# A change to a kernel

A Trainium2 kernel in raw Bass. Each change is traced through the code before it is run; then its result is given, and at the end why.

## The inputs

From the reference program:

~~~python
D_MODEL = 1024
BATCH = 1
SEQ = 128
DEPTH = 1
DEC_BATCH = 1
DEC_SEQ = 256
PAST_LEN = 128
GRID_W = 64
D_GROUP = 512
N_MIXERS = 3
D_MIX = N_MIXERS * D_GROUP
LRU_BLOCKS = 8
LRU_BLOCK = D_GROUP // LRU_BLOCKS
CONV_W = 4
CONV_PAD = (2, 1)
LRU_C = 8.0
HG_HEADS = 4
HG_DK = D_GROUP // HG_HEADS
HG_DV = D_GROUP // HG_HEADS
HG_CHUNK = 16
ML_HEADS = 4
ML_DH = D_GROUP // ML_HEADS
ML_CHUNK = 64
N_EXPERTS = 16
N_GROUPS = 4
EXPERTS_PER_GROUP = N_EXPERTS // N_GROUPS
TOP_K = 2
D_FF = 512
ALPHA = (2.0 * DEPTH) ** 0.25
BETA = (8.0 * DEPTH) ** -0.25
EPS = 1e-5
NEG = -1e30
TINY = 1e-30
IN_COLS = (D_GROUP,) * 11 + (4 * ML_HEADS,)
D_IN = sum(IN_COLS)
IN_SPLITS = tuple(sum(IN_COLS[:i + 1]) for i in range(len(IN_COLS) - 1))
ML_GATE_OFF = D_IN - 4 * ML_HEADS
kernel_name = 'hybrid_rglru_hgrn2_mlstm_moe_diffusion_step'
~~~

The reference program's inputs, by name, type and shape:

~~~text
x_prompt: float32 [1, 128, 1024]
x_sample: float32 [1, 256, 1024]
state_lru_h: float32 [1, 1, 2, 512]
state_hgrn_S: float32 [1, 1, 2, 4, 128, 128]
state_mlstm_C: float32 [1, 1, 2, 4, 128, 128]
state_mlstm_n: float32 [1, 1, 2, 4, 128]
state_mlstm_m: float32 [1, 1, 2, 4]
c: float32 [1, 1024]
c_ctx: float32 [1024]
w_ada: float32 [1, 1024, 6144]
b_ada: float32 [1, 6144]
w_in: float32 [1, 1024, 5648]
b_in: float32 [1, 5648]
conv_w: float32 [1, 4, 512]
conv_b: float32 [1, 512]
lru_wa: float32 [1, 2, 8, 64, 64]
lru_ba: float32 [1, 2, 512]
lru_wx: float32 [1, 2, 8, 64, 64]
lru_bx: float32 [1, 2, 512]
lru_lam: float32 [1, 2, 512]
hg_lb: float32 [1, 2, 512]
hg_norm_g: float32 [1, 512]
ml_norm_g: float32 [1, 512]
w_out: float32 [1, 1536, 1024]
ln1_g: float32 [1, 1024]
ln1_b: float32 [1, 1024]
ln2_g: float32 [1, 1024]
ln2_b: float32 [1, 1024]
w_router: float32 [1024, 16]
b_router: float32 [16]
w_gate: float32 [1, 16, 1024, 512]
w_up: float32 [1, 16, 1024, 512]
w_down: float32 [1, 16, 512, 1024]
~~~

## The kernel

This version passes the check below. Parts that the changes do not touch are left out, as marked.

~~~python
from contextlib import ExitStack
import concourse.bass as bass
from concourse import mybir
F32 = mybir.dt.float32
F32R = mybir.dt.float32r
I32 = mybir.dt.int32
U8 = mybir.dt.uint8
ALU = mybir.AluOpType
ACT = mybir.ActivationFunctionType
AX = mybir.AxisListType
P = 128
D = 1024
KD = D // P
G = 512
C = G // P
SEQ = 128
LAT = 256
T = SEQ + LAT
NT = T // P
SPANS = [(0, SEQ), (SEQ, T)]
H = 4
NE = 16
NG = 4
NPAIR = NE // 2
D_IN = 11 * G + 16
GATE_OFF = 11 * G
ALPHA = 2.0 ** 0.25
EPS = 1e-5
TINY = 1e-30
BIG = 1e30
KSCALE = float(P) ** -0.5
U = C * T
LEVELS = 7
PIECE = 4096
NSLOT = 3
QUARTER = PIECE // 4
ROOM = T
GATE_NEXT = (8, 9, 14, 15)
WIN_ORDER = ["rx", "gq", "gff", "gfb", "mq", "mk", "rg", "gi", "mv", "go", "mo"]
BULK = ["gff", "gfb", "gq", "go", "mo"]
WIN_COL = {"rx": 0, "rg": 1, "gq": 2, "gff": 3, "gfb": 4, "gi": 5, "go": 6, "mq": 7, "mk": 8, "mv": 9, "mo": 10}
EARLY_ADA = (1, 3)
WOUT = [21, 22, 23]
FIRST_EXPERT = 24
TOP_BANK = 11
TOP_SCORES = 15
ZERO_AFTER = {3: 2, 4: 3, 5: 3, 6: 2, 7: 2}
A_BIN, A_ADA, A_CONVW, A_CONVB, A_HGG, A_MLG, A_ROWS = 0, 44, 92, 108, 112, 116, 120
B_BA, B_BX, B_LAM, B_LB, B_H0, B_N0, B_ROWS = 0, 8, 16, 24, 32, 40, 48
SH1, SC1, G1, SH2, SC2, G2 = range(6)
SEMS = (
    "c_in rows_in x_in pos_in consts_in masks_in masks_cast gate_w_in lru_w_in gi_bias_in mv_bias_in mini_in s0_in c0_in x2_in pos2_in ln_in out_h "
    "out_S out_C out_n out_m out_y z_ready lb_diff lb_exp lam_abs lam_exp z_taken silu_zeroed sel_ready pos_added cols_ready mod1_ready h_hi "
    "rx_conv sp_ready lru_zeroed gates_ready gates_taken lru_act lru_den lru_sqrt lru_done tok_taken rows_zeroed gate_rows gcol_zeroed gcol_in bulk ones_ready "
    "dve pool ident_blocks banks_cleared sco_top sco_full hg_start hg_scores hg_taken hg_level hg_final kb_T kb_T_sb s_fin s_fin_sb o_ready o_sq o_sum o_ln o_rstd o_T yh_done "
    "o_norm f_abs f_exp f_ln m_rows c_T c_cols bc_ready p_exp p_mask kT_ready ke_ready "
    "kT_sb cfin_ready cfin_sb w_ready si_ready qs_ready num_ready ml_scores floor_cols n0_ready h_done h_var h_ln h_rstd hn_ready hn_T ym_done "
    "mod2_ready mod_stored g_in yr_done yh_full t_taken y_ready ln_var ln_std h2_ready h2_T h2_T_sb logits_ready "
    "smax_ready sexp_ready mask_ready ranks_ready route_ready "
    "sg_ready act_ready act_T act_T_sb out_sb hi_ready lo_dve unit_used h_lo hg_hi hg_lo act_lo zero_tile in_zeroed dispatched xg_T "
    "picked_scaled ln2_var ln2_std out_tile"
).split()
def ada(n):
    return [("ada_row", n), ("ada_col", n)]
def schedule():
    steps = [("cond",), ("ada_row", 0), ("rows",)] + [("xT", 0, half) for half in range(2)] + [("ada_row", 2)]
    steps += [("xT", i, half) for i in range(1, NT) for half in range(2)]
    steps += [("ada_col", 0), ("ada_col", 2), ("h", 0), ("ada_row", 1), ("ada_row", 3), ("ada_col", 1), ("first",), ("ada_col", 3), ("h", 1)]
    u = {g: [("tok", g, q) if g in ("gi", "mv") else ("chan", g, q) for q in range(4)] for g in WIN_ORDER}
    rx, gq, gff, gfb, mq, mk, rg, gi, mv, go, mo = [u[g] for g in WIN_ORDER]
    steps += [rx[0], ("sp",), rx[1], ("conv", 0), rx[2], ("conv", 1), rx[3], ("conv", 2), ("gates",)]
    steps += [gq[0], ("conv", 3), ("rows1",), gq[1], ("rows_ln",), gq[2], ("lru_mm", 0, 0), ("rows2",), gq[3], ("lru_mm", 0, 1)]
    steps += [gff[0], ("cT",), ("lru_mm", 1, 0), gff[1], ("lru_mm", 1, 1), gff[2], ("lru_act", 0), ("lru_den", 0), gff[3], ("lru_act", 1), ("lru_den", 1)]
    steps += [gfb[0], ("lru_sqrt", 0), ("lru_sqrt", 1), ("lru_scan", 0), gfb[1], ("lru_mm", 2, 0), ("bulk", "gff"), ("lru_scan", 1), gfb[2],
              ("lru_mm", 2, 1), ("prep", 0, 0), ("prep", 0, 1), gfb[3], ("lru_mm", 3, 0), ("bulk", "gfb"), ("prep", 0, 2), ("prep", 0, 3)]
    steps += [mq[0], ("lru_mm", 3, 1), ("prep", 1, 0), ("prep", 1, 1), mq[1], ("bulk", "gq"), ("prep", 1, 2), ("prep", 1, 3), ("qfb",),
              ("lru_act", 2), ("diag",), mq[2], ("diag_take",), ("lru_den", 2), ("lru_act", 3), ("level", 0), mq[3], ("take", 0), ("scale", 0),
              ("lru_den", 3), ("lru_sqrt", 2), ("lru_sqrt", 3), mk[0], ("lru_scan", 2)]
    steps += [("level", 1), mk[1], ("take", 1), ("scale", 1), ("ada_row", 4), mk[2], ("lru_scan", 3), ("ada_col", 4)]
    steps += [("level", 2), mk[3], ("take", 2), ("scale", 2), ("mod", 4), rg[0]]
    steps += [("level", 3), rg[1], ("take", 3), ("scale", 3), ("yr", 0), rg[2], ("yr", 1)]
    steps += [("level", 4), ("ada_row", 5), rg[3], ("take", 4), ("scale", 4), ("ada_col", 5), ("yr", 2), gi[0]]
    steps += [("level", 5), gi[1], ("scale", 5), ("yr", 3), ("mod", 5), gi[2]]
    steps += [("level", 6), gi[3], ("scale", 6), ("tok_take", "gi"), ("take", 6), ("ada_row", 6), ("ada_col", 6), mv[0], ("mod", 6)]
    steps += [("level", 7), mv[1], ("fin_T", 0), ("scx",), mv[2], ("fin_mm", 0), ("fin_T", 1), mv[3], ("fin_mm", 1), ("tok_take", "mv")]
    steps += [("hg_out", 0), ("kT",), ("ada_row", 7), ("hg_out", 1), ("hg_out", 2), ("ada_col", 7), ("ada_row", 8), ("o_rstd",), ("ml_rows", 0),
              ("ml_scores", 0), ("ada_col", 8), ("mod", 7), go[0], ("mod", 8), ("o_norm",), ("ada_row", 9), ("ml_w", 0), ("hg_T",), ("ada_col", 9),
              ("yh",), ("mod", 9)]
    fill = [go[1], go[2], go[3], mo[0], mo[1], mo[2], mo[3]]
    for n in range(8):
        h, odd = n // 2, n % 2
        if n < 7:
            steps.append(("ml_rows", n + 1))
        if n < 2:
            steps.append(("ada_row", 10 + n))
        steps.append(("ml_cfin", n))
        if n < 7:
            steps += [("ml_scores", n + 1), fill[n], ("ml_w", n + 1)]
        if n < 2:
            steps += [("ada_col", 10 + n), ("mod", 10 + n)]
        if n == 3:
            steps += [("modT",), ("bulk", "go")]
        if n == 4:
            steps.append(("yh_gate",))
        if n == 7:
            steps.append(("bulk", "mo"))
        if odd and h:
            steps.append(("ml_norm", h - 1))
        steps.append(("ml_out", n))
        if odd and h:
            steps.append(("ml_T", h - 1))
        if h and not odd:
            steps.append(("ml_rstd", h - 1))
        steps.append(("ml_fin", n))
        if odd and h:
            steps.append(("ml_gate", h - 1))
    steps.append(("ml_rstd", H - 1))
    return steps
JOBS = schedule()
def piece_of(job):
    if job[0] == "ada_row":
        return None if job[1] in EARLY_ADA else ("ada", job[1])
    if job[0] in ("tok", "chan"):
        return ("win", job[1])
    return None
PIECES = []
UNIT = {}
for _job in JOBS:
    _p = piece_of(_job)
    if _p is not None and _p not in PIECES:
        PIECES.append(_p)
    if _p is not None and _p[0] == "win":
        UNIT[_job] = len(UNIT)
MIX_UNITS = len(UNIT)
BY_COLUMN = [_job[0] == "chan" for _job in UNIT]
UNIT_PIECE = [PIECES.index(piece_of(_job)) for _job in UNIT]
Z_READY, TAKEN, Z_BANK, BANK_FREE = {}, {}, {}, {}
Z_COUNT = ACT_COUNT = TOK_COUNT = 0
LAST_IN = {}
_bank, _banks = 0, 3
for _job in JOBS:
    if _job[0] == "hg_out":
        _banks = 2
    if _job[0] == "ml_T":
        Z_BANK[_job] = [_bank]
        BANK_FREE[_job] = [LAST_IN[_bank]]
        LAST_IN[_bank] = ("t_taken", _job[1] + 1)
        _bank = (_bank + 1) % _banks
    if _job[0] in ("cond", "rows", "xT", "ada_row", "ada_col", "chan", "gates", "modT") or _job[0] == "tok" and _job[2] == 0:
        _width = NT if _job[0] == "tok" else 1
        _key = _job[:2] if _width > 1 else _job
        _mine = [(_bank + _i) % _banks for _i in range(_width)]
        Z_BANK[_key] = _mine
        BANK_FREE[_key] = [LAST_IN[_b] for _b in _mine if _b in LAST_IN]
        Z_COUNT += _width
        Z_READY[_key] = Z_COUNT
        for _i, _b in enumerate(_mine):
            if _width > 1:
                TOK_COUNT += 1
                LAST_IN[_b] = ("tok_taken", TOK_COUNT)
            else:
# ... lines 162 to 166 left out
USED = []
MIX_USED = 0
for _job in UNIT:
    if _job[0] == "tok" and _job[2] < 3:
        MIX_USED += 1
        USED.append(("unit_used", MIX_USED))
    else:
        USED.append(("z_ready", Z_READY[_job[:2] if _job[0] == "tok" else _job]))
UNITS = list(UNIT)
MIX_DVE = MIX_UNITS
W_BLOCKS = [((0, 0, P, 0), (P, P, T, 1), (3 * P, 2 * P, T, 2)),
            ((0, 0, P, 0), (P, P, 2 * P, 1), (2 * P, P, T, 2))]
def down_at(last):
    return 8 if last else 10
def halves(ap, h):
    v = ap.rearrange("p (b x) -> p b x", x=2 * h)
    return v[:, :, 0:h], v[:, :, h:2 * h]
def build(nc, a, outs):
    with ExitStack() as ctx:
        def sb(name, shape, dt=F32):
            return ctx.enter_context(nc.sbuf_tensor(name, shape, dt))
        S = {n: ctx.enter_context(nc.semaphore(n)) for n in SEMS}
        ring_full = [ctx.enter_context(nc.semaphore(f"ring_full{n}")) for n in range(NSLOT)]
        ring2_full = [ctx.enter_context(nc.semaphore(f"ring2_full{n}")) for n in range(NSLOT)]
        early_in = [ctx.enter_context(nc.semaphore(f"early_in{n}")) for n in range(len(EARLY_ADA))]
        xg_full = [ctx.enter_context(nc.semaphore(f"xg_full{n}")) for n in range(2)]
        out_rows = [ctx.enter_context(nc.semaphore(f"out_rows{n}")) for n in range(2)]
        picked = [ctx.enter_context(nc.semaphore(f"picked{n}")) for n in range(NT)]
        slot_rows = nc.dram_tensor("slot_rows", [NE * ROOM, D], F32, kind="Internal").ap()
        mod_rows = nc.dram_tensor("mod_rows", [2 * 32, P], F32, kind="Internal").ap()
        slot_outs = nc.dram_tensor("slot_outs", [NE * ROOM, D], F32, kind="Internal").ap()
        base = (nc.sbuf_base + 31) // 32 * 32
        words = 53200
        ctx.enter_context(nc.sbuf_tensor("fence", [P, words], F32))
        def place(name, off, n, dt=F32):
            assert off + n <= words
            return nc.alloc_sbuf_tensor_at(name, [P, n], dt, offset=base + 4 * off)[:, :]
# ... lines 204 to 213 left out
        ps = ctx.enter_context(nc.psum_tensor("ps", [P, 8, 512], F32))
        at = [0]
        def carve(n):
            at[0] += n
            assert at[0] <= 912
            return small[:, at[0] - n:at[0]]
        arena_end = place("arena_end", 15 * U, NT * H * (P + 1))
        def unit(i, off=0, n=U):
            return arena[:, i * U + off:i * U + off + n]
# ... lines 223 to 254 left out
        HH, HL = [x.rearrange("p (k t) -> p k t", k=KD) for x in (h_hi, h_lo)]
# ... lines 256 to 260 left out
        RX, XC = unit(14), unit(7)
        R_, I_ = [[unit(u, off, 768) for u in (10, 13)] for off in (0, 768)]
        A_ = [unit(3, 0, 768), unit(14, 768, 768)]
        HB = [unit(14, 0, 768), unit(11, 0, 768)]
# ... lines 265 to 267 left out
        QFF, FF, FB = unit(4), unit(5), unit(6)
        QFB, KBF, KBB = unit(0), unit(1), unit(2)
        VH = unit(10).rearrange("p (i n) -> p i n", i=NT)
        S0 = unit(3, 0, 1024).rearrange("p (x e) -> p x e", x=8)
        SCO = unit(11).rearrange("p (i h t) -> p i h t", i=NT, h=H)
        SCX = unit(12, 0, 1024).rearrange("p (d h t) -> p d h t", d=2, h=H)
# ... lines 274 to 277 left out
        YR, YH, YM = unit(13), unit(14), unit(10)
        MQ, MK = unit(8), unit(9)
        MV = arena_end.rearrange("p (i h e) -> p i h e", i=NT, h=H)
        S_FIN = unit(6, 0, 1024).rearrange("p (x e) -> p x e", x=8)
        KB_T = unit(14, 1024, 512).rearrange("p (b s) -> p b s", b=4)
        O_SQ = unit(2).rearrange("p (i h e) -> p i h e", i=NT, h=H)
        O_N = unit(1).rearrange("p (i h e) -> p i h e", i=NT, h=H)
        HR = 36
        GI, GF = [unit(0, T * n, T)[0:HR, :] for n in range(2)]
        FE, BR = [unit(2, T * n, T)[0:HR, :] for n in range(2)]
        MR = unit(3, 1024, T)[0:HR, :]
        CR, NBM = GI, FE
        KTOK = unit(12, 1024, 512)
        C0 = unit(5, 0, 8 * (P + 1)).rearrange("p (x e) -> p x e", x=8)
        PW_ = unit(11, 0, 1024).rearrange("p (b x) -> p b x", b=2)
        WW = arena[:, 11 * U + 1024:11 * U + 2048].rearrange("p (b x) -> p b x", b=2)
        QS = unit(3, 0, 512).rearrange("p (b x) -> p b x", b=2)
        SI = unit(3, 512, 512).rearrange("p (b x) -> p b x", b=2)
        HS = unit(4, 0, 768).rearrange("p (b i e) -> p b i e", b=2, i=NT)
        HB_, HN = [unit(4, 768 + T * n, T).rearrange("p (i e) -> p i e", i=NT) for n in range(2)]
        GO, MO = unit(0), unit(2)
        mod_sb = unit(3, 1408, P)
        KE = unit(5, 1040, 256).rearrange("p (b x) -> p b x", b=2)
# ... lines 301 to 304 left out
        C_FIN = unit(7, 0, 1024).rearrange("p (x e) -> p x e", x=8)
        def moe(off, n):
            return arena[:, off:off + n]
# ... lines 308 to 316 left out
        def tok16(n):
            return moe(6144 + 48 * n, 48).rearrange("p (i e) -> p i e", i=NT)
# ... lines 319 to 331 left out
        HG = [[place(f"slot_tokens_{x}{b}", o_hg + 2048 * b + 1024 * j, 1024, F32R).rearrange("p (k j) -> p k j", k=KD)
               for j, x in enumerate(("hi", "lo"))] for b in range(2)]
        OUT = [place(f"expert_out{b}", o_hg + 4096 + 1024 * b, 1024) for b in range(2)]
        XG = [extra, moe(5120, 1024)]
        SG = moe(3072, 512)
        AC = moe(3584, 512)
        ACH, ACL = [place(f"expert_act_{x}", 4096 + 512 * j, 512, F32R).rearrange("p (k j) -> p k j", k=C)
                    for j, x in enumerate(("hi", "lo"))]
        PICK = moe(12288, 6 * D).rearrange("p (c i d) -> p c i d", c=2, i=NT)
        def expert_slot(j, b):
            return (ring2, ring)[b == 0][:, j if b else (FIRST_EXPERT + j) % NSLOT, :]
        def raw_unit(slot, q, by_column):
            if by_column:
                return ring[:, slot, :].rearrange("p (k n) -> p k n", k=KD)[:, :, q * P:(q + 1) * P]
            return ring[:, slot, q * QUARTER:(q + 1) * QUARTER]
        def part_unit(part, q, by_column):
            return part[:, q, :].rearrange("p (k n) -> p k n", k=KD) if by_column else part[:, q, :]
        def chunk(ap, c):
            return ap[:, c * T:(c + 1) * T]
        block = ctx.enter_context(nc.Block())
        @block.sync
        def _(sp):
            win_v = a["w_in"][0].rearrange("(k p) n -> p k n", p=P)
            ada_v = a["w_ada"][0].rearrange("(k p) n -> p k n", p=P)
            def piece(n, src, k):
                sp.dma_start(ring[:, n % NSLOT, :].rearrange("p (k n) -> p k n", k=k), src).then_inc(ring_full[n % NSLOT], 16)
            def slot_free(n):
                if n >= NSLOT:
                    what, old = PIECES[n - NSLOT]
                    if what == "ada":
                        sp.wait_ge(S["z_ready"], Z_READY[("ada_row", old)])
                    else:
                        sp.wait_ge(S["lo_dve"], max(u for u in range(MIX_UNITS) if UNIT_PIECE[u] == n - NSLOT) + 1)
            def early_piece(x):
                sp.dma_start(early[x], ada_v[:, :, EARLY_ADA[x] * G:(EARLY_ADA[x] + 1) * G]).then_inc(early_in[x], 16)
            zeroed = [0]
            for n, (what, name) in enumerate(PIECES):
# ... lines 369 to 371 left out
                else:
# ... lines 373 to 375 left out
                    piece(n, win_v[:, :, WIN_COL[name] * G:(WIN_COL[name] + 1) * G], KD)
                for _ in range(ZERO_AFTER.get(n, 0)):
                    if zeroed[0] == 0:
                        sp.wait_ge(S["zero_tile"], 1)
# ... lines 380 to 387 left out
            def expert_piece(e, j, b):
                src = a[names[j]][0][e].rearrange("a (k p) n -> p (a k) n", p=P)
                full = ring2_full[j] if b else ring_full[(FIRST_EXPERT + j) % NSLOT]
                sp.dma_start(expert_slot(j, b).rearrange("p (k n) -> p k n", k=C if j == 2 else KD), src).then_inc(full, 16)
            def slot_tokens(base, e, b):
                src = slot_rows[base * P:(base + NE) * P, :].rearrange("(e r) d -> e r d", r=P)[e]
                sp.dma_start(XG[b], src.rearrange("a r d -> r (a d)")).then_inc(xg_full[b], 16)
            def slot_results(base, e, b):
                dst = slot_outs[base * P:(base + NE) * P, :].rearrange("(e r) d -> e r d", r=P)[e]
                sp.dma_start(dst.rearrange("a r d -> r (a d)"), OUT[b]).then_inc(out_rows[b], 16)
            def first_experts(b):
                for j in range(3):
                    expert_piece(bass.ds(b, 1), j, b)
            def refill(base, e, b, stored):
                n = e + base
                sp.wait_ge(S["xg_T"], 2 * n + 2)
                slot_tokens(base, bass.ds(e + 2, 1), b)
                for j, count in ((0, 4), (1, 8)):
                    sp.wait_ge(S["lo_dve"], 12 * n + (MIX_DVE + count))
                    expert_piece(bass.ds(e + 2, 1), j, b)
                if stored:
                    sp.wait_ge(S["out_sb"], 2 * n)
                    slot_results(base, bass.ds(e - 1, 1), 1 - b)
                sp.wait_ge(S["lo_dve"], 12 * n + (MIX_DVE + 14))
                expert_piece(bass.ds(e + 2, 1), 2, b)
            def expert_pass(base):
                for b in range(2):
                    slot_tokens(base, bass.ds(b, 1), b)
                refill(base, 0, 0, False)
                refill(base, 1, 1, True)
                with sp.Fori(1, NPAIR - 1) as i:
                    for b in range(2):
                        refill(base, 2 * i + b, b, True)
                for e in (NE - 3, NE - 2, NE - 1):
                    sp.wait_ge(S["out_sb"], 2 * (base + e) + 2)
                    slot_results(base, bass.ds(e, 1), e % 2)
# ... lines 424 to 439 left out
        def _(pool):
# ... lines 441 to 454 left out
            pool.dma_start(m0_cols, a["state_mlstm_m"][0, 0].rearrange("d h -> (d h)").partition_broadcast(P)).then_inc(S["mini_in"], 16)
            pool.dma_start(gi_bias, a["b_in"][0, WIN_COL["gi"] * G:(WIN_COL["gi"] + 1) * G].partition_broadcast(P)).then_inc(S["gi_bias_in"], 16)
            for d in range(2):
                pool.memset(w_bd[d], 0.0).then_inc(S["lru_zeroed"], 1)
# ... lines 459 to 472 left out
            pool.wait_ge(S["lru_done"], C)
            pool.dma_start(mv_bias, a["b_in"][0, WIN_COL["mv"] * G:(WIN_COL["mv"] + 1) * G].partition_broadcast(P)).then_inc(S["mv_bias_in"], 16)
            pool.dma_start(S0, a["state_hgrn_S"][0, 0].rearrange("d h p e -> p (d h) e")).then_inc(S["s0_in"], 16)
            pool.dma_start(outs[2][0, 0].rearrange("d (c p) -> p d c", p=P), h_fin, allow_slow_non_contiguous=True).then_inc(S["out_h"], 16)
# ... lines 477 to 483 left out
            for n in range(8):
# ... lines 485 to 488 left out
                for part, nb in ((v[:, 0:2, :], 2), (v[:, 3:4, :], 1)):
                    ins = pool.affine_select(out=part, in_=part, compare_op=ALU.is_ge, fill=0.0, base=0,
                                             pattern=[[0, nb], [sgn, P]], channel_multiplier=-sgn)
                    ins.then_inc(S["p_mask"], 1)
            pool.wait_ge(S["cfin_sb"], 16)
            pool.dma_start(outs[4][0, 0].rearrange("d h p e -> p (d h) e"), C_FIN).then_inc(S["out_C"], 16)
            pool.dma_start(outs[5][0, 0].rearrange("d h p -> p (d h)"), n_fin, allow_slow_non_contiguous=True).then_inc(S["out_n"], 16)
            sem, value = TAKEN[("chan", "mo", C - 1)]
            pool.wait_ge(S[sem], value)
            pool.wait_ge(S["mod_stored"], 16)
            def modulation(dst, v):
                for s in range(2):
                    src = mod_rows[32 * s + 8 * v:32 * s + 8 * v + 8, :].rearrange("v p -> (v p)").partition_broadcast(P)
                    pool.dma_start(dst[:, s, :], src).then_inc(S["g_in"], 16)
# ... lines 503 to 526 left out
            def pick(rows):
                for i in range(NT):
                    for c in range(2):
                        pool.indirect_dma_start(PICK[:, c, i, :], None, slot_outs[0:rows, :],
                                                bass.IndirectOffsetOnAxis(row_i[:, NT * c + i:NT * c + i + 1], 0)).then_inc(picked[i], 16)
# ... lines 532 to 546 left out
        def _(act):
            done = {}
            def step(ins, name):
                done[name] = done.get(name, 0) + 1
                ins.then_inc(S[name], 1)
                act.wait_ge(S[name], done[name])
            def rows(dst, at_, src, n):
                act.dma_start(dst[at_:at_ + n, :], src).then_inc(S["rows_in"], 16)
# ... lines 555 to 567 left out
            bias_col = {g: A_BIN + 4 * WIN_COL[g] for g in WIN_COL}
            dst_of = {"rx": RX, "rg": YR, "gq": QFF, "gff": FF, "gfb": FB, "go": GO, "mq": MQ, "mk": MK, "mo": MO}
            rounded = [0]
            def hi_to(last):
                while rounded[0] <= min(last, MIX_UNITS - 1):
                    u = rounded[0]
                    p = UNIT_PIECE[u]
                    act.wait_ge(ring_full[p % NSLOT], 16 * (p // NSLOT + 1))
                    if u >= 4:
                        act.wait_ge(S[USED[u - 4][0]], USED[u - 4][1])
                    col = BY_COLUMN[u]
                    act.activation(part_unit(w_hi, u % 4, col), raw_unit(p % NSLOT, u % 4, col), ACT.Copy).then_inc(S["hi_ready"], 1)
                    rounded[0] += 1
            def head_rstd(h):
                act.wait_ge(S["h_var"], h + 1)
                act.activation(h_rstd, h_mv[:, :, 1], ACT.Ln, bias=eps).then_inc(S["h_ln"], 1)
                act.wait_ge(S["h_ln"], h + 1)
                act.activation(h_rstd, h_rstd, ACT.Exp, scale=-0.5).then_inc(S["h_rstd"], 1)
            for job in JOBS:
                kind = job[0]
# ... lines 588 to 601 left out
                elif kind == "xT":
# ... lines 603 to 606 left out
                    if (i, half) == (NT - 1, 1):
                        act.wait_ge(S["lb_diff"], 1)
                        act.activation(tiny_tmp[:, 0:8], tiny_tmp[:, 0:8], ACT.Exp).then_inc(S["lb_exp"], 1)
                        act.wait_ge(S["lam_abs"], 1)
                        act.activation(nsp, nsp, ACT.Exp, scale=-1.0).then_inc(S["lam_exp"], 1)
                elif kind == "ada_row":
                    act.wait_ge(S["z_ready"], Z_READY[job])
                    act.activation(ada_rows[:, job[1] // 2 % 2 if job[1] < 4 else job[1] % 2, :], bank, ACT.Identity).then_inc(S["z_taken"], 1)
                elif kind == "ada_col":
                    act.wait_ge(S["z_ready"], Z_READY[job])
                    act.activation(modc[:, 4 * job[1]:4 * job[1] + 4, :], bank[:, 0:8].rearrange("p (c s) -> p c s", s=2),
                                   ACT.Identity).then_inc(S["z_taken"], 1)
                elif kind == "h":
                    act.wait_ge(S["mod1_ready"], job[1] + 1)
                    for k in range(4 * job[1], 4 * job[1] + 4):
                        for s, (t0, t1) in enumerate(SPANS):
                            act.activation(HH[:, k, t0:t1], hT[:, k, t0:t1], ACT.Identity, bias=modc[:, k, s:s + 1],
                                           scale=sc1p[:, k, s:s + 1]).then_inc(S["h_hi"], 1)
                    if job[1] == 1:
                        hi_to(3)
# ... lines 627 to 638 left out
                elif kind == "chan":
                    _, g, c = job
                    bias = colsA[:, bias_col[g] + c:bias_col[g] + c + 1]
                    if g == "rg" and c == 0:
                        act.wait_ge(S["lru_done"], C)
                    act.wait_ge(S["z_ready"], Z_READY[job])
                    if g == "mk":
                        act.wait_ge(S["sp_ready"], 1)
                        act.activation(chunk(MK, c), bank[:, 0:T], ACT.Identity, bias=tiny_tmp[:, 28 + c:29 + c], scale=KSCALE).then_inc(S["z_taken"], 1)
                    else:
                        act.activation(chunk(dst_of[g], c), bank[:, 0:T], ACT.Gelu_apprx_tanh if g == "rg" else ACT.Identity, bias=bias).then_inc(S["z_taken"], 1)
                    hi_to(UNIT[job] + 4)
                elif kind == "lru_mm":
                    _, c, d = job
                    act.wait_ge(S["gates_ready"], 2 * c + d + 1)
# ... lines 654 to 658 left out
                    act.activation(I_[c % 2][:, d * T:(d + 1) * T], ps[:, 4, 0:T], ACT.Sigmoid,
                                   bias=colsB[:, B_BX + 4 * d + c:B_BX + 4 * d + c + 1]).then_inc(S["gates_taken"], 1)
                elif kind == "lru_act":
                    c = job[1]
                    r_, a_ = R_[c % 2], A_[c % 2]
# ... lines 664 to 666 left out
                    for d in range(2):
                        k = 4 * d + c
                        step(act.activation(a_[:, d * T:(d + 1) * T], r_[:, d * T:(d + 1) * T], ACT.Exp, scale=nsp[:, k:k + 1]), "lru_act")
                    for d in range(2):
                        k = 4 * d + c
                        step(act.activation(r_[:, d * T:(d + 1) * T], r_[:, d * T:(d + 1) * T], ACT.Tanh, scale=psp[:, k:k + 1]), "lru_act")
                    step(act.activation(HB[c % 2], a_, ACT.Square), "lru_act")
                elif kind == "lru_sqrt":
                    act.wait_ge(S["lru_den"], job[1] + 1)
                    act.activation(R_[job[1] % 2], R_[job[1] % 2], ACT.Sqrt).then_inc(S["lru_sqrt"], 1)
                elif kind == "bulk":
                    g = job[1]
                    whole = dst_of[g]
                    sem, value = TAKEN[("chan", g, C - 1)]
                    act.wait_ge(S[sem], value)
                    act.activation(whole, whole, ACT.Silu if g in ("gq", "go") else ACT.Sigmoid).then_inc(S["bulk"], 1)
                elif kind == "modT":
                    act.wait_ge(S["z_ready"], Z_READY[job])
                    act.activation(mod_sb[0:64, :], bank[0:64, 0:P], ACT.Identity).then_inc(S["z_taken"], 1)
                    sem, value = TAKEN[job]
                    act.wait_ge(S[sem], value)
                    act.dma_start(mod_rows, mod_sb[0:64, :]).then_inc(S["mod_stored"], 16)
                elif kind == "take" and job[1] == 6:
                    act.wait_ge(S["in_zeroed"], 16 * 12)
                    act.wait_ge(S["hg_scores"], TOP_SCORES)
                    for i in range(NT):
                        act.activation(SCO[:, i], ps[:, 5 + (TOP_BANK + i) % 3, :].rearrange("p (h t) -> p h t", h=H), ACT.Identity).then_inc(S["sco_top"], 1)
                elif kind == "rows_ln":
                    act.wait_ge(S["f_abs"], 1)
                    act.activation(FE, FE, ACT.Exp, scale=-1.0).then_inc(S["f_exp"], 1)
                    act.wait_ge(S["f_exp"], 1)
                    act.activation(FE, FE, ACT.Ln, bias=1.0).then_inc(S["f_ln"], 1)
                elif kind == "fin_T":
                    act.wait_ge(S["kb_T"], job[1] + 1)
                    if job[1]:
                        act.wait_ge(S["s_fin"], 1)
                    act.activation(KB_T, ps[:, 3, :].rearrange("p (b s) -> p b s", b=4), ACT.Identity).then_inc(S["kb_T_sb"], 1)
                elif kind == "fin_mm":
                    d = job[1]
                    act.wait_ge(S["s_fin"], d + 1)
                    act.wait_ge(S["hg_final"], 1)
                    act.activation(S_FIN[:, 4 * d:4 * d + 4, :], ps[:, 4, :].rearrange("p (b s) -> p b s", b=4), ACT.Identity).then_inc(S["s_fin_sb"], 1)
                elif kind == "cT":
                    act.wait_ge(S["c_T"], 1)
                    turned = [ps[:, 5 + x, 0:192].rearrange("p (i d x) -> p d i x", i=NT, d=2)[:, :, :, 0:H] for x in range(2)]
                    act.activation(c_cols, turned[0], ACT.Identity).then_inc(S["c_cols"], 1)
                    act.activation(floor_cols, turned[1], ACT.Exp).then_inc(S["floor_cols"], 1)
                elif kind == "hg_out":
                    i = job[1]
                    act.wait_ge(S["o_ready"], i + 1)
                    act.activation(O_SQ[:, i], ps[:, 5 + i, :].rearrange("p (h e) -> p h e", h=H), ACT.Square).then_inc(S["o_sq"], 1)
                elif kind == "o_rstd":
                    act.wait_ge(S["o_sum"], NT)
                    act.activation(o_ss, o_ss, ACT.Ln, scale=1.0 / P, bias=eps).then_inc(S["o_ln"], 1)
                    act.wait_ge(S["o_ln"], 1)
                    act.activation(o_ss, o_ss, ACT.Exp, scale=-0.5).then_inc(S["o_rstd"], 1)
                elif kind == "kT":
                    act.wait_ge(S["kT_ready"], 1)
                    act.wait_ge(S["sco_full"], 1)
                    act.activation(KTOK, ps[:, 4, :], ACT.Identity).then_inc(S["kT_sb"], 1)
                elif kind == "ml_w":
                    n = job[1]
                    h, d, b = n // 2, n % 2, n % 2
# ... lines 730 to 732 left out
                    if n >= 2:
                        act.wait_ge(S["qs_ready"], n - 1)
                    act.activation(SI[:, b, :], ps[:, 3, SEQ:T], ACT.Exp, scale=-1.0,
                                   bias=m0_cols[:, 4 * d + h:4 * d + h + 1]).then_inc(S["si_ready"], 1)
                    if n >= 2:
                        act.wait_ge(S["w_ready"], n - 1)
                    for o, t0, t1, i in W_BLOCKS[d]:
                        act.activation(PW_[:, b, o:o + t1 - t0], ps[:, 3, t0:t1], ACT.Exp, scale=-1.0,
                                       bias=c_cols[:, d, i, h:h + 1]).then_inc(S["p_exp"], 1)
                elif kind == "ml_cfin":
# ... lines 743 to 748 left out
                    act.activation(n_fin[:, 4 * d + h:4 * d + h + 1], ps[:, 2, P:P + 1], ACT.Identity).then_inc(S["cfin_sb"], 1)
                elif kind == "ml_rstd":
                    head_rstd(job[1])
            def split_rows(i):
                act.wait_ge(S["ln_var"], i + 1)
                act.activation(rstd, mv_stats[:, 13:14], ACT.Sqrt, bias=eps).then_inc(S["ln_std"], 1)
            def turned_rows(i):
                for half in range(2):
                    act.wait_ge(S["h2_T"], 2 * i + half + 1)
                    act.activation(h2T[:, 4 * half:4 * half + 4, :], ps[:, 6 + half, :].rearrange("p (k t) -> p k t", k=4),
                                   ACT.Identity).then_inc(S["h2_T_sb"], 1)
# ... lines 760 to 767 left out
            def hi(n, at_, raw, q, first=None):
                if first is not None:
                    act.wait_ge(*first)
                act.wait_ge(S["unit_used"], 12 * n + (MIX_USED + at_ - 3))
                act.activation(w_hi[:, at_ % 4, :], raw[:, q * QUARTER:(q + 1) * QUARTER], ACT.Copy).then_inc(S["hi_ready"], 1)
            def landed(j, pair, b):
                if b:
                    return ring2_full[j], 16 * pair + 16
                return ring_full[(FIRST_EXPERT + j) % NSLOT], 16 * pair + 16 * ((FIRST_EXPERT + j) // NSLOT + 1)
            def silu(n):
                act.wait_ge(S["unit_used"], 12 * n + (MIX_USED + 4))
                act.activation(SG, ps[:, 3, :], ACT.Silu).then_inc(S["sg_ready"], 1)
            def tokens_hi(n, b):
                for half in range(2):
                    act.wait_ge(S["xg_T"], 2 * n + (half + 1))
                    act.activation(HG[b][0][:, 4 * half:4 * half + 4, :], ps[:, half, :].rearrange("p (k j) -> p k j", k=4),
                                   ACT.Copy).then_inc(S["hg_hi"], 1)
            def act_hi(n):
                act.wait_ge(S["act_T"], n + 1)
                act.activation(ACH, ps[:, 2, :].rearrange("p (k j) -> p k j", k=C), ACT.Copy).then_inc(S["act_T_sb"], 1)
            def out_rows_sb(n, pair, b, last=False):
                act.wait_ge(S["unit_used"], 12 * n + (MIX_USED + down_at(last) + 4))
                if pair is not None:
                    act.wait_ge(out_rows[b], 16 * pair)
                for half in range(2):
                    act.activation(OUT[b][:, half * G:(half + 1) * G], ps[:, 5 + half, :], ACT.Copy).then_inc(S["out_sb"], 1)
# ... lines 794 to 845 left out
            for i in range(NT):
                act.wait_ge(picked[i], 32)
                act.activation(PICK[:, 0, i, :], PICK[:, 0, i, :], ACT.Identity, scale=pick_w[:, 0, i:i + 1]).then_inc(S["picked_scaled"], 1)
            for i in range(NT):
                act.wait_ge(S["ln2_var"], i + 1)
                act.activation(rstd, mv_stats[:, 13:14], ACT.Sqrt, bias=eps).then_inc(S["ln2_std"], 1)
        @block.tensor
        def _(pe):
            def mm(out, lhsT, rhs, start=True, stop=True, open_=False):
                return pe.matmul(out, lhsT, rhs, start=start, stop=stop, skip_group_check=open_)
            def slot(n, k):
                return ring[:, n % NSLOT, :].rearrange("p (k n) -> p k n", k=k)
            def full(n):
                pe.wait_ge(ring_full[n % NSLOT], 16 * (n // NSLOT + 1))
            def mm3(out, lhsT, rhs, first, last):
                mm(out, lhsT[1], rhs[0], first, False)
                mm(out, lhsT[0], rhs[1], False, False)
                return mm(out, lhsT[0], rhs[0], False, last)
            def weights(u):
                pe.wait_ge(S["lo_dve"], u + 1)
                return [part_unit(x, u % 4, BY_COLUMN[u]) for x in (w_hi, w_lo)]
            hg_job = [0]
            top_banks = []
            def hg_bank():
                m = hg_job[0]
                hg_job[0] += 1
                if m >= 3:
                    pe.wait_ge(S["hg_taken"], m - 2)
                return ps[:, 5 + m % 3, :]
            def heads(bank):
                return bank.rearrange("p (h t) -> p h t", h=H)
            def blocks(out, *pairs):
                for i in range(NT):
                    for h in range(H):
                        x = 32 * (H * i + h)
                        for n, (k, q) in enumerate(pairs):
                            for j in range(4):
                                t0 = i * P + 32 * j
                                last = mm(out[32 * j:32 * j + 32, x:x + 32], chunk(k, h)[:, t0:t0 + 32], chunk(q, h)[:, t0:t0 + 32],
                                          n == 0, n == len(pairs) - 1)
                return last
            def hg_mul(out, k, q, s, t, start=True, stop=True):
                return mm(out, k[:, s:s + P], q[:, t:t + P], start, stop)
# ... lines 889 to 914 left out
            def normed_T(h, out):
                pe.wait_ge(S["hn_ready"], h + 1)
                for i in range(NT):
                    last = pe.transpose(out[:, i * P:(i + 1) * P], HN[:, i, :], ident)
                last.then_inc(S["hn_T"], 1)
            def project(i, half, parts):
                for kk in parts:
                    y = (YR, YH, YM)[kk // 4]
                    last = mm(ps[:, 2 * i + half, :], chunk(y, kk % 4)[:, i * P:(i + 1) * P],
                              slot(WOUT[kk // 4], C)[:, kk % 4, half * 512:(half + 1) * 512], kk == 0, kk == 11)
                return last
            for job in JOBS:
# ... lines 927 to 968 left out
                    sem, value = TAKEN[("ada_row", job[1])]
# ... lines 970 to 1068 left out
                elif kind == "hg_T":
                    pe.wait_ge(S["o_norm"], NT)
                    for i in range(NT):
                        for h in range(H):
# ... lines 1073 to 1081 left out
                elif kind == "ml_scores":
# ... lines 1083 to 1091 left out
                    for o, t0, t1, i in W_BLOCKS[d]:
                        last = mm(ps[:, (4, 7)[n % 2], o:o + t1 - t0], k[:, i * P:(i + 1) * P], q[:, t0:t1])
                    last.then_inc(S["ml_scores"], 1)
                elif kind == "ml_cfin":
                    n = job[1]
# ... lines 1097 to 1165 left out
            def turn(n, b, pair, before=True):
                pe.wait_ge(xg_full[b], 16 * pair + 16)
                if before:
                    pe.wait_ge(S["hg_lo"], 2 * n)
                for half in range(2):
                    for k in range(4):
                        last = pe.transpose(ps[:, half, k * P:(k + 1) * P], XG[b][:, (4 * half + k) * P:(4 * half + k + 1) * P], ident)
                    last.then_inc(S["xg_T"], 1)
            def unit_of(n, at_):
                pe.wait_ge(S["lo_dve"], 12 * n + (MIX_DVE + at_ + 1))
                return [x[:, at_ % 4, :] for x in (w_hi, w_lo)]
            def gate_up(n, at_, q, b, bank):
                w = unit_of(n, at_)
                for kk in range(2):
                    k = 2 * q + kk
                    last = mm3(ps[:, bank, :], [x[:, k, :] for x in HG[b]], [x[:, kk * G:(kk + 1) * G] for x in w], k == 0, k == KD - 1)
                last.then_inc(S["unit_used"], 1)
            def act_transpose(n):
                pe.wait_ge(S["act_ready"], n + 1)
                for k in range(C):
                    last = pe.transpose(ps[:, 2, k * P:(k + 1) * P], AC[:, k * P:(k + 1) * P], ident)
                last.then_inc(S["act_T"], 1)
            def down(n, last_one=False, before=True):
                pe.wait_ge(S["act_lo"], n + 1)
                if before:
                    pe.wait_ge(S["out_sb"], 2 * n)
                for q in range(4):
                    w = unit_of(n, down_at(last_one) + q)
                    for half in range(2):
                        last = mm3(ps[:, 5 + half, :], [x[:, q, :] for x in (ACH, ACL)], [x[:, half * G:(half + 1) * G] for x in w],
                                   q == 0, q == 3)
                    last.then_inc(S["unit_used"], 1)
# ... lines 1198 to 1235 left out
        def _(dve):
            done = {}
            def step(ins, name="dve"):
                done[name] = done.get(name, 0) + 1
                ins.then_inc(S[name], 1)
                dve.wait_ge(S[name], done[name])
            def taken_by_act(job):
                sem, value = TAKEN[job]
                dve.wait_ge(S[sem], value)
# ... lines 1245 to 1277 left out
                sem, value = TAKEN[("ada_col", 2 + half)]
# ... lines 1279 to 1289 left out
            def lo_to(last):
                while split[0] <= min(last, MIX_UNITS - 1):
                    u = split[0]
                    split[0] += 1
                    dve.wait_ge(S["hi_ready"], u + 1)
                    col = BY_COLUMN[u]
                    raw, hi, lo = raw_unit(UNIT_PIECE[u] % NSLOT, u % 4, col), part_unit(w_hi, u % 4, col), part_unit(w_lo, u % 4, col)
                    tt(lo, raw, hi.bitcast(F32), ALU.subtract).then_inc(S["lo_dve"], 1)
            taken, heard = [0], [0]
            def scores_in():
                taken[0] += 1
                heard[0] += 1
                dve.wait_ge(S["hg_scores"], heard[0])
                return ps[:, 5 + (taken[0] - 1) % 3, :]
            def blocks_in():
                return scores_in()[:, 0:384].rearrange("p (x t) -> p x t", t=32)
            yv = YH.rearrange("p (h t) -> p h t", h=H)
            def normed(h):
                dve.wait_ge(S["h_rstd"], h + 1)
                for i in range(NT):
                    step(ts(HN[:, i, :], HS[:, h % 2, i, :], h_mv[:, i, 0:1], h_rstd[:, i:i + 1], ALU.subtract, ALU.mult),
                         "hn_ready" if i == NT - 1 else "dve")
            def transformed(g):
                dve.wait_ge(S["bulk"], BULK.index(g) + 1)
            def gained_head(h):
                dve.wait_ge(S["hn_T"], h + 1)
                step(ts(chunk(YM, h), ps[:, Z_BANK[("ml_T", h)][0], 0:T], colsA[:, A_MLG + h:A_MLG + h + 1], None, ALU.mult), "t_taken")
            for job in JOBS:
# ... lines 1318 to 1352 left out
                elif kind == "lru_den":
                    c = job[1]
                    r_, i_, lt = R_[c % 2], I_[c % 2], HB[c % 2]
                    dve.wait_ge(S["lru_act"], 5 * c + 5)
                    step(ts(lt, lt, 1.0, None, ALU.add))
                    step(stt(r_, r_, 0.0, lt, ALU.max, ALU.mult), "lru_den")
                    iv = i_.rearrange("p (d t) -> p d t", d=2)
                    step(tt(iv, iv, chunk(XC, c).unsqueeze(1).broadcast_to([P, 2, T]), ALU.mult))
                elif kind == "lru_scan":
                    c = job[1]
                    r_, i_, a_, hb = R_[c % 2], I_[c % 2], A_[c % 2], HB[c % 2]
                    dve.wait_ge(S["lru_sqrt"], c + 1)
                    step(tt(i_, i_, r_, ALU.mult))
                    for d in range(2):
# ... lines 1367 to 1494 left out
                elif kind == "o_norm":
                    dve.wait_ge(S["o_rstd"], 1)
                    for i in range(NT):
                        step(tt(O_N[:, i], ps[:, 5 + i, :].rearrange("p (h e) -> p h e", h=H), o_ss[:, i, :].unsqueeze(2).broadcast_to([P, H, P]),
# ... lines 1499 to 1507 left out
                elif kind == "ml_w":
# ... lines 1509 to 1517 left out
                    step(ts(KE[:, b, :], KTOK[:, h * P:(h + 1) * P], PW_[:, b, last:last + 1], None, ALU.mult), "ke_ready")
                    dve.wait_ge(S["ml_scores"], n + 1)
                    step(tt(WW[:, b, :], PW_[:, b, :], ps[:, (4, 7)[b], :], ALU.mult), "w_ready")
                elif kind == "ml_fin":
# ... lines 1522 to 1546 left out
            def norm(i, v, name, last="dve"):
                x = X1[:, i, :]
                for half in range(2):
                    step(dve.bn_stats(mv_stats[:, 6 * half:6 * half + 6], x[:, half * 512:(half + 1) * 512]))
                step(dve.bn_aggr(mv_stats[:, 12:14], mv_stats[:, 0:12]), name + "_var")
                dve.wait_ge(S[name + "_std"], i + 1)
                step(dve.reciprocal(rstd, rstd))
                step(stt(x, x, mv_stats[:, 12:13], ln_b[:, v, :], ALU.subtract, ALU.mult))
                step(stt(x, x, rstd, ln_b[:, v + 1, :], ALU.mult, ALU.add), last)
# ... lines 1556 to 1570 left out
            def over3(x, n=NE):
                return x.unsqueeze(2).broadcast_to([P, NT, n])
# ... lines 1573 to 1593 left out
            def first_max(out, x, tmp, n):
                step(dve.tensor_reduce(r3[3], x, AX.X, ALU.max))
                step(tt(tmp, x, over3(r3[3], n), ALU.is_equal))
                step(tt(tmp, tmp, desc16[:, 0:n].unsqueeze(1).broadcast_to([P, NT, n]), ALU.mult))
                step(dve.tensor_reduce(r3[4], tmp, AX.X, ALU.max))
                step(tt(out, tmp, over3(r3[4], n), ALU.is_equal))
            first_max(g12[0], g12[4], g12[1], NG)
            step(ts(g12[1], g12[0], BIG, -BIG, ALU.mult, ALU.add))
            def per_expert(x):
                return x.unsqueeze(3).broadcast_to([P, NT, NG, NG])
            def grouped(x):
                return x.rearrange("p i (g e) -> p i g e", g=NG)
# ... lines 1606 to 1630 left out
            def lo(n, at_, raw, q):
                dve.wait_ge(S["hi_ready"], 12 * n + (MIX_UNITS + at_ + 1))
                tt(w_lo[:, at_ % 4, :], raw[:, q * QUARTER:(q + 1) * QUARTER], w_hi[:, at_ % 4, :].bitcast(F32),
                   ALU.subtract).then_inc(S["lo_dve"], 1)
            def tokens_lo(n, b):
                for half in range(2):
                    dve.wait_ge(S["hg_hi"], 2 * n + (half + 1))
                    sl = slice(4 * half, 4 * half + 4)
                    tt(HG[b][1][:, sl, :], ps[:, half, :].rearrange("p (k j) -> p k j", k=4), HG[b][0][:, sl, :].bitcast(F32),
                       ALU.subtract).then_inc(S["hg_lo"], 1)
            def gated(n):
                dve.wait_ge(S["sg_ready"], n + 1)
                dve.wait_ge(S["unit_used"], 12 * n + (MIX_USED + 8))
                tt(AC, SG, ps[:, 4, :], ALU.mult).then_inc(S["act_ready"], 1)
            def act_lo(n):
                dve.wait_ge(S["act_T_sb"], n + 1)
                tt(ACL, ps[:, 2, :].rearrange("p (k j) -> p k j", k=C), ACH.bitcast(F32), ALU.subtract).then_inc(S["act_lo"], 1)
# ... lines 1648 to 1692 left out
_INS = ["x_prompt", "x_sample", "state_lru_h", "state_hgrn_S", "state_mlstm_C", "state_mlstm_n", "state_mlstm_m", "c", "c_ctx",
        "w_ada", "b_ada", "w_in", "b_in", "conv_w", "conv_b", "lru_wa", "lru_ba", "lru_wx", "lru_bx", "lru_lam", "hg_lb",
        "hg_norm_g", "ml_norm_g", "w_out", "ln1_g", "ln1_b", "ln2_g", "ln2_b", "w_router", "b_router", "w_gate", "w_up", "w_down"]
_OUTS = [(1, SEQ, D), (1, LAT, D), (1, 1, 2, G), (1, 1, 2, H, P, P), (1, 1, 2, H, P, P), (1, 1, 2, H, P), (1, 1, 2, H)]
# ... lines 1697 to 1717 left out
def kernel(**inputs):
# ... lines 1719 to 1726 left out
    for name, value in named.items():
        arrays[f"in_{name}"] = value
        args[name] = nc.dram_tensor(f"in_{name}", value.shape, _mybir.dt.from_np(value.dtype), kind="ExternalInput").ap()
    outs = [nc.dram_tensor(f"out_{i}", shape, _mybir.dt.float32, kind="ExternalOutput").ap() for i, shape in enumerate(_OUTS)]
# ... lines 1731 to 1734 left out
~~~

## The check

Each version is built for the chip and then run in the instruction-level simulator with its race detector on. The run must end, and the outputs must be finite and agree with the reference within bounds. A version can fail by a data race, a semaphore race, a deadlock, NaN or inf, wrong values, a read of memory that it has not written, or a refusal by the build. The simulator fills memory that was never written with NaN and refuses most reads of bytes that still belong to an earlier tile.

## Change 1, to the kernel above

~~~diff
--- before.py
+++ after.py
@@ -37,14 +37,14 @@
 ROOM = T
 GATE_NEXT = (8, 9, 14, 15)
 WIN_ORDER = ["rx", "gq", "gff", "gfb", "mq", "mk", "rg", "gi", "mv", "go", "mo"]
-BULK = ["gff", "gfb", "gq", "go", "mo"]
+BULK = ["gq", "gff", "gfb", "go", "mo"]
 WIN_COL = {"rx": 0, "rg": 1, "gq": 2, "gff": 3, "gfb": 4, "gi": 5, "go": 6, "mq": 7, "mk": 8, "mv": 9, "mo": 10}
 EARLY_ADA = (1, 3)
 WOUT = [21, 22, 23]
 FIRST_EXPERT = 24
 TOP_BANK = 11
 TOP_SCORES = 15
-ZERO_AFTER = {3: 2, 4: 3, 5: 3, 6: 2, 7: 2}
+ZERO_AFTER = {3: 2, 4: 2, 6: 2, 8: 2, 10: 2, 12: 2}
 A_BIN, A_ADA, A_CONVW, A_CONVB, A_HGG, A_MLG, A_ROWS = 0, 44, 92, 108, 112, 116, 120
 B_BA, B_BX, B_LAM, B_LB, B_H0, B_N0, B_ROWS = 0, 8, 16, 24, 32, 40, 48
 SH1, SC1, G1, SH2, SC2, G2 = range(6)
@@ -69,51 +69,49 @@
     u = {g: [("tok", g, q) if g in ("gi", "mv") else ("chan", g, q) for q in range(4)] for g in WIN_ORDER}
     rx, gq, gff, gfb, mq, mk, rg, gi, mv, go, mo = [u[g] for g in WIN_ORDER]
     steps += [rx[0], ("sp",), rx[1], ("conv", 0), rx[2], ("conv", 1), rx[3], ("conv", 2), ("gates",)]
-    steps += [gq[0], ("conv", 3), ("rows1",), gq[1], ("rows_ln",), gq[2], ("lru_mm", 0, 0), ("rows2",), gq[3], ("lru_mm", 0, 1)]
-    steps += [gff[0], ("cT",), ("lru_mm", 1, 0), gff[1], ("lru_mm", 1, 1), gff[2], ("lru_act", 0), ("lru_den", 0), gff[3], ("lru_act", 1), ("lru_den", 1)]
-    steps += [gfb[0], ("lru_sqrt", 0), ("lru_sqrt", 1), ("lru_scan", 0), gfb[1], ("lru_mm", 2, 0), ("bulk", "gff"), ("lru_scan", 1), gfb[2],
-              ("lru_mm", 2, 1), ("prep", 0, 0), ("prep", 0, 1), gfb[3], ("lru_mm", 3, 0), ("bulk", "gfb"), ("prep", 0, 2), ("prep", 0, 3)]
-    steps += [mq[0], ("lru_mm", 3, 1), ("prep", 1, 0), ("prep", 1, 1), mq[1], ("bulk", "gq"), ("prep", 1, 2), ("prep", 1, 3), ("qfb",),
-              ("lru_act", 2), ("diag",), mq[2], ("diag_take",), ("lru_den", 2), ("lru_act", 3), ("level", 0), mq[3], ("take", 0), ("scale", 0),
-              ("lru_den", 3), ("lru_sqrt", 2), ("lru_sqrt", 3), mk[0], ("lru_scan", 2)]
-    steps += [("level", 1), mk[1], ("take", 1), ("scale", 1), ("ada_row", 4), mk[2], ("lru_scan", 3), ("ada_col", 4)]
-    steps += [("level", 2), mk[3], ("take", 2), ("scale", 2), ("mod", 4), rg[0]]
-    steps += [("level", 3), rg[1], ("take", 3), ("scale", 3), ("yr", 0), rg[2], ("yr", 1)]
-    steps += [("level", 4), ("ada_row", 5), rg[3], ("take", 4), ("scale", 4), ("ada_col", 5), ("yr", 2), gi[0]]
-    steps += [("level", 5), gi[1], ("scale", 5), ("yr", 3), ("mod", 5), gi[2]]
-    steps += [("level", 6), gi[3], ("scale", 6), ("tok_take", "gi"), ("take", 6), ("ada_row", 6), ("ada_col", 6), mv[0], ("mod", 6)]
-    steps += [("level", 7), mv[1], ("fin_T", 0), ("scx",), mv[2], ("fin_mm", 0), ("fin_T", 1), mv[3], ("fin_mm", 1), ("tok_take", "mv")]
-    steps += [("hg_out", 0), ("kT",), ("ada_row", 7), ("hg_out", 1), ("hg_out", 2), ("ada_col", 7), ("ada_row", 8), ("o_rstd",), ("ml_rows", 0),
-              ("ml_scores", 0), ("ada_col", 8), ("mod", 7), go[0], ("mod", 8), ("o_norm",), ("ada_row", 9), ("ml_w", 0), ("hg_T",), ("ada_col", 9),
-              ("yh",), ("mod", 9)]
+    steps += [gq[0], ("conv", 3), ("rows1",), gq[1], ("rows_ln",), ("lru_mm", 0, 0), gq[2], ("lru_mm", 0, 1), ("rows2",), gq[3], ("lru_mm", 1, 0)]
+    steps += [gff[0], ("lru_mm", 1, 1), ("cT",), ("lru_act", 0), ("lru_den", 0), gff[1], ("lru_act", 1), ("lru_den", 1), ("lru_sqrt", 0), ("lru_sqrt", 1)]
+    steps += [gff[2], ("lru_scan", 0), ("bulk", "gq"), ("ada_row", 4), gff[3], ("lru_mm", 2, 0), ("ada_col", 4), ("lru_scan", 1), ("bulk", "gff")]
+    steps += [gfb[0], ("lru_mm", 2, 1), ("mod", 4), ("prep", 0, 0), ("prep", 0, 1), gfb[1], ("lru_mm", 3, 0), ("prep", 0, 2), ("prep", 0, 3)]
+    steps += [gfb[2], ("lru_mm", 3, 1), ("lru_act", 2), ("lru_den", 2), ("ada_row", 5), gfb[3], ("lru_act", 3), ("lru_den", 3), ("ada_col", 5)]
+    steps += [("lru_sqrt", 2), ("lru_sqrt", 3), ("bulk", "gfb"), ("lru_scan", 2), ("mod", 5)]
+    steps += [mq[0], ("lru_scan", 3), ("prep", 1, 0), ("prep", 1, 1), mq[1], ("prep", 1, 2), ("prep", 1, 3), ("qfb",), mq[2], ("diag",), ("ada_row", 6)]
+    steps += [mq[3], ("diag_take",), ("ada_col", 6), ("level", 0), mk[0], ("take", 0), ("scale", 0), mk[1], ("mod", 6)]
+    steps += [("level", 1), mk[2], ("take", 1), ("scale", 1), ("ada_row", 7), mk[3], ("ada_col", 7)]
+    steps += [("level", 2), rg[0], ("take", 2), ("scale", 2), ("mod", 7), rg[1]]
+    steps += [("level", 3), rg[2], ("take", 3), ("scale", 3), ("yr", 0), ("ada_row", 8), rg[3], ("yr", 1), ("ada_col", 8)]
+    steps += [("level", 4), gi[0], ("take", 4), ("scale", 4), ("mod", 8), ("yr", 2), gi[1]]
+    steps += [("level", 5), gi[2], ("scale", 5), ("yr", 3), ("ada_row", 9), gi[3], ("ada_col", 9)]
+    steps += [("level", 6), mv[0], ("scale", 6), ("tok_take", "gi"), ("take", 6), mv[1], ("mod", 9)]
+    steps += [("level", 7), ("ada_row", 10), mv[2], ("fin_T", 0), ("scx",), ("ada_col", 10), ("fin_mm", 0), ("fin_T", 1), mv[3], ("fin_mm", 1), ("mod", 10),
+              ("tok_take", "mv")]
+    steps += [("hg_out", 0), ("kT",), ("hg_out", 1), ("hg_out", 2), ("o_rstd",), ("ml_rows", 0), ("ml_scores", 0), ("ml_w", 0), go[0], ("o_norm",),
+              ("ada_row", 11), ("hg_T",), ("ada_col", 11), ("yh",), ("mod", 11)]
     fill = [go[1], go[2], go[3], mo[0], mo[1], mo[2], mo[3]]
     for n in range(8):
         h, odd = n // 2, n % 2
         if n < 7:
             steps.append(("ml_rows", n + 1))
-        if n < 2:
-            steps.append(("ada_row", 10 + n))
         steps.append(("ml_cfin", n))
         if n < 7:
-            steps += [("ml_scores", n + 1), fill[n], ("ml_w", n + 1)]
-        if n < 2:
-            steps += [("ada_col", 10 + n), ("mod", 10 + n)]
+            steps += [("ml_scores", n + 1), ("ml_w", n + 1)]
+        if h and odd:
+            steps += [("ml_T", h - 1), ("ml_gate", h - 1)]
+        if h and not odd:
+            steps.append(("ml_rstd", h - 1))
+        if n < 7:
+            steps.append(fill[n])
+        if n == 1:
+            steps.append(("modT",))
         if n == 3:
-            steps += [("modT",), ("bulk", "go")]
+            steps.append(("bulk", "go"))
         if n == 4:
             steps.append(("yh_gate",))
         if n == 7:
             steps.append(("bulk", "mo"))
-        if odd and h:
+        steps += [("ml_out", n), ("ml_fin", n)]
+        if h and not odd:
             steps.append(("ml_norm", h - 1))
-        steps.append(("ml_out", n))
-        if odd and h:
-            steps.append(("ml_T", h - 1))
-        if h and not odd:
-            steps.append(("ml_rstd", h - 1))
-        steps.append(("ml_fin", n))
-        if odd and h:
-            steps.append(("ml_gate", h - 1))
     steps.append(("ml_rstd", H - 1))
     return steps
 JOBS = schedule()
~~~

### Trace

1. The diff in order.
   - `BULK` is reordered to gq, gff, gfb, go, mo. It sets the `bulk` counts that `transformed` waits on.
   - `ZERO_AFTER` moves from pieces 3..7 to pieces 3, 4, 6, 8, 10, 12. It touches the zero DMAs on the sync queue and `in_zeroed`.
   - Lru part of `schedule()`: `lru_mm` moves up one slot each, `bulk gq` comes before `bulk gff`, and ada_row/ada_col 4 and 5 move into gff and gfb. This touches PSUM banks 0..2, ring slots and `ada_rows`.
   - Level part: ada 6..10 move forward among mq, mk, rg, gi and mv.
   - hg_out part: ada 11 moves before the ml loop, and `ml_w 0` moves before go[0].
   - ml loop: `ml_T`/`ml_gate` move ahead of `fill[n]`, `ml_norm` goes to the end of the even trip, and `modT` goes to n==1.

2. Bulk counts. `transformed(g)` waits `BULK.index(g) + 1`. The new order of bulk jobs is gq (after gff[2]), gff (after gff[3]), gfb, go (n==3), mo (n==7). The indices match 1..5. In-place `bulk gq` waits `TAKEN[("chan","gq",3)]`, and gq[3] precedes it. This closes.

3. Zeroing. The old sum is 2+3+3+2+2 = 12 and the new sum is 2·6 = 12, so `act.wait_ge(S["in_zeroed"], 16 * 12)` is still reachable if piece 12 is issued before `take 6`.
   - New PIECES: ada0 0, ada2 1, rx 2, gq 3, gff 4, ada4 5, gfb 6, ada5 7, mq 8, ada6 9, mk 10, ada7 11, rg 12, ada8 13, gi 14, ada9 15, mv 16, ada10 17, go 18, ada11 19, mo 20.
   - That is 21 pieces, so `WOUT = [21, 22, 23]` still fits. rg is 12, and it is loaded for rg[0], before `take 6`. The count holds.

4. Does the ring deadlock through ACT's look-ahead `hi_to(UNIT[job] + 4)`? Piece n needs piece n-3 freed.
   - At gfb[0] ACT wants mq (piece 8), which needs piece 5 = ada4. ada_row 4 comes before gff[3].
   - At mq[0] it wants mk (10), which needs 7 = ada5, done before gfb[3].
   - At mk[0] it wants rg (12), which needs 9 = ada6, issued before mq[3].
   - At rg[0] it wants gi (14), which needs 11 = ada7, issued before mk[3].
   - For mv (16), piece 13 = ada8 is needed, and its row comes before rg[3].
   - For go (18), piece 15 = ada9 is needed, and its row comes before gi[3].
   - For mo (20), piece 17 = ada10 is needed, before mv[2].
   
   The ring itself makes no cycle.

5. `ada_rows` halves. For n ≥ 4 the half is `job[1] % 2`. Each ada_col n precedes ada_row n+1 in the new list (4, 5, ..., 11), and ACT waits for the column's `z_ready` before going on. A half is therefore read before it is rewritten.

6. PSUM banks of the z rotation. `_banks = 3` until `("hg_out", 0)`. A tok group is allocated once, at q == 0, with `_width = NT` = 3:
   `_mine = [(_bank + _i) % _banks for _i in range(_width)]`.
   Three out of three banks are taken. Then `LAST_IN[_b] = ("tok_taken", TOK_COUNT)` is set for each of them. gi gets counts 1, 2, 3 and mv gets 4, 5, 6.

   How long are they held? tok units are row quarters: `BY_COLUMN` is false, and `raw_unit` gives `ring[:, slot, q*QUARTER:...]`, which is 2 of the 8 k slices. All four quarters are needed for one output. This agrees with `USED`: quarters 0..2 signal `unit_used`, and only quarter 3 uses `z_ready` of the group. The banks stay occupied from gi[0] through gi[3] and until `("tok_take", "gi")`.

7. Is anything that needs a z bank now inside such a span? Old gi span: gi[0], level 5, gi[1], scale, yr, mod 5, gi[2], level 6, gi[3], scale, tok_take. It holds no ada_row, ada_col or chan. Old mv span: mod 6, level 7, fin_T, scx, fin_mm; none either.
   New gi span: gi[0] (level 4 line), take 4, scale 4, mod 8, yr 2, gi[1], level 5, gi[2], scale 5, yr 3, `("ada_row", 9), gi[3], ("ada_col", 9)`, level 6, mv[0], scale 6, tok_take gi.
   ada_row 9 is in the key list that takes a bank. Its bank is one of gi's three, so `BANK_FREE[("ada_row", 9)] = [("tok_taken", 1)]` (the rotation returns to gi's first bank after three).

8. Follow it. PE runs JOBS in order. At ada_row 9 it must wait `tok_taken` ≥ 1. That increment belongs to the gi take on DVE, which cannot have its data before PE finishes gi[3]. `Z_READY` for gi counts 3 beyond the preceding jobs, and quarter 3 is what signals it. gi[3] stands behind ada_row 9 on PE. PE waits on DVE and DVE waits on PE. ACT sits at ada_row 9's `z_ready`, which is also never reached.
   The PE line that consumes `BANK_FREE` is within an omitted stretch, but the table exists only for that wait. Without it, ada_row 9 would overwrite an open gi sum and the `z_ready` order would break, so it fails either way.

9. Further instances of the same kind. mv[0] stands before tok_take gi while PE passes ada_col 9 as well. mv[0] on PE waits for `tok_taken` from a take placed later in DVE's list, which alone is harmless because gi[3] is already issued. ada_row 10 and ada_col 10 lie between mv[1] and mv[3] while mv owns all three banks, which makes a second cycle of the same form.

10. Could an earlier fault be met first?
    - `lru_mm` 1 before `lru_act 0` uses the other `R_`/`I_` halves (c % 2).
    - `lru_mm` 2 follows `lru_scan 0`, and `lru_mm` 3 follows `lru_scan 1`.
    - `rows2` and `cT` keep their order with `rows_ln`, and cT uses banks 5 and 6 while the lru gates use banks 3 and 4 here.
    - ada 4..8 lie between chan jobs of width 1, where each bank is released by an earlier job.
    
    No earlier fault shows. `hg_level` is partly left out.

11. ml loop, briefly. For head h-1, rstd and norm are at n = 2h, and T and gate at n = 2h+1. The order is kept. `modT` at n==1 follows `mod 11`. None of this is reached.

12. Weighing: the cycle at ada_row 9 inside the open gi group is independent of timing and comes before every later suspicion. The forecast is a hang in the first level section: PE waits on `tok_taken`, DVE on `z_ready` for gi.

Verdict before the run: it deadlocks (chance of passing: 4 in 100).

### Result

The version deadlocked.

~~~text
DeadlockException: Deadlock detected!
simulate(): machine quiescent with 13 timeline(s) still parked — deadlock:
  Core 0: PE waits for DVE, DVE waits for ACT, ACT waits for PE.
  The program has branches, so an instruction said to be still to come may never run.
  Core 0: PE is stuck at I-4259 (EventSemaphore, just before kernel.py:853): tok_taken (Sem144) is 0 and must be >= 1. DVE I-7818 (TensorTensor, kernel.py:1466) would add 1, but comes 8 instructions after I-7802, where DVE is stuck; 5 more instructions would add to it.
  Core 0: DVE is stuck at I-7802 (TensorTensor, kernel.py:1295): hi_ready (Sem225) is 35 and must be >= 36. ACT I-1082 (Activation, kernel.py:577) would add 1, but comes 2 instructions after I-1079, whe
~~~

## Trying a fix

Step 8 found it: PE's `tok_taken` 0 against 1 is `ada_row` 9 inside open gi. DVE's `hi_ready` 35 against 36 is the look-ahead to mv[3]; ACT's clause is cut. Unit 36's rounding needs mv[0]'s `unit_used`.

~~~diff
--- before.py
+++ after.py
@@ -82,9 +82,9 @@
     steps += [("level", 3), rg[2], ("take", 3), ("scale", 3), ("yr", 0), ("ada_row", 8), rg[3], ("yr", 1), ("ada_col", 8)]
     steps += [("level", 4), gi[0], ("take", 4), ("scale", 4), ("mod", 8), ("yr", 2), gi[1]]
-    steps += [("level", 5), gi[2], ("scale", 5), ("yr", 3), ("ada_row", 9), gi[3], ("ada_col", 9)]
-    steps += [("level", 6), mv[0], ("scale", 6), ("tok_take", "gi"), ("take", 6), mv[1], ("mod", 9)]
-    steps += [("level", 7), ("ada_row", 10), mv[2], ("fin_T", 0), ("scx",), ("ada_col", 10), ("fin_mm", 0), ("fin_T", 1), mv[3], ("fin_mm", 1), ("mod", 10),
+    steps += [("level", 5), gi[2], ("scale", 5), ("yr", 3), gi[3]]
+    steps += [("level", 6), ("scale", 6), ("tok_take", "gi"), ("take", 6), ("ada_row", 9), ("ada_col", 9), mv[0], mv[1], ("mod", 9)]
+    steps += [("level", 7), mv[2], ("fin_T", 0), ("scx",), ("fin_mm", 0), ("fin_T", 1), mv[3], ("fin_mm", 1),
               ("tok_take", "mv")]
-    steps += [("hg_out", 0), ("kT",), ("hg_out", 1), ("hg_out", 2), ("o_rstd",), ("ml_rows", 0), ("ml_scores", 0), ("ml_w", 0), go[0], ("o_norm",),
+    steps += [("hg_out", 0), ("kT",), ("ada_row", 10), ("hg_out", 1), ("hg_out", 2), ("ada_col", 10), ("o_rstd",), ("ml_rows", 0), ("ml_scores", 0), ("mod", 10), ("ml_w", 0), go[0], ("o_norm",),
               ("ada_row", 11), ("hg_T",), ("ada_col", 11), ("yh",), ("mod", 11)]
     fill = [go[1], go[2], go[3], mo[0], mo[1], mo[2], mo[3]]
~~~

No job asks for a z bank inside an open gi or mv group, and mv[0] follows the gi take. Piece numbers stay: ada9 15, mv 16, ada10 17, go 18. `ada_row` 9 precedes mv[0], which looks ahead to go; `ada_row` 10 precedes go[0], which looks ahead to mo. From `hg_out` on, the rotation uses banks 0 and 1 only. The main risk is a hidden fault in the reordered ml loop or in a left-out wait. Chance of passing: 66 in 100.

The patched version passed the check.

The run confirms that the patched order runs to its end and passes; it was not run on a chip. The patch cures the fault. It takes `ada_row` 9 out of the gi span and `ada_row` 10 out of the mv span, and puts mv[0] after the gi take. The try's claim on mv[0], and the forecast's on its look-ahead, guess at left-out tok code. The mv[0] and ada 10 moves were not tested alone.

## Why change 1 failed

A job that takes a z bank may not stand between the first and the last quarter of a tok group, because the group owns all three banks until its `tok_take`, and PE cannot get past that job to the last quarter. After the last quarter and before the take, such a job is safe only if nothing that the take must wait for depends on it or on PE work behind it. The rule comes from the code, its in-order job lists and its bank bookkeeping.

Before the change every ada job stood outside the gi and mv spans. A chip would hang too: the same waits can never be met, and the Trainium skill's page "Debugging Trainium Hangs" names unsatisfiable semaphore waits as a cause.

The trace in hindsight. The verdict was right. Steps 6 to 8 decided it: the banks held by gi, ada_row 9 inside the span, `tok_taken` ≥ 1. That PE wait rested on left-out lines; the message settles it.

Step 12 is false in "DVE on `z_ready` for gi", and step 8 in "DVE waits on PE": DVE is parked at `hi_ready`, so ACT is the third link. Step 12's "first level section" is also wrong: ada_row 9 stands on the `("level", 5)` line, after levels 0 to 4. Step 1's "`lru_mm` moves up one slot each" does not hold for `lru_mm` 2 and 3; `("lru_mm", 2, 0)`, for example, moves up two units, from after gfb[1] to after gff[3]. That slip does not bear on the hang.

Step 9's mv[0] before the take was not run alone; the patched version has the take before mv[0]. Step 9's ada 10 cycle was not reached, and is absent there too.

To carry over. When jobs of an in-order schedule are moved, list for each multi-bank group the span from its first job to its take, and check that nothing the take must wait for, such as the group's last quarter or a look-ahead split, itself waits on or behind a job inside the span that needs one of those banks.
